# Transformer block with mLSTM, differential attention and routed expert feed-forward

A Trainium2 kernel in Tile, and a series of changes to it. Each change is traced through the code, then its result is given.

The kernel normalises and projects 16 blocks of 128 tokens, runs mLSTM and differential attention over four heads, then projects the result and routes each token to experts through a table in DRAM. In the expert phase, pool `mo` holds the token and intermediate tiles in SBUF and pool `pm` the PSUM tiles; `expert` is traced for three cases by token count (`second` is 0, `M` or `P`). GpSimd gathers token rows into `xg0` or `xg1`, TensorE transposes and multiplies them, ScalarE and VectorE split operands into high and low float32r parts, and `emit` scatters the scaled result into `out` with an accumulating DMA. Experts with more than 256 tokens are finished by a closing dynamic loop. Semaphores and slot releases are generated from the recorded reads and writes of each tile.

## The inputs

The reference program's inputs, by name, type and shape:

~~~text
x: float32 [1, 2048, 1024]
norm1_w: float32 [1, 1024]
w_in: float32 [1, 1024, 3592]
b_igate: float32 [1, 4]
b_fgate: float32 [1, 4]
conv_w: float32 [1, 4, 1024]
conv_b: float32 [1, 1024]
m_norm_w: float32 [1, 128]
q_norm_w: float32 [1, 64]
k_norm_w: float32 [1, 64]
lambda_q1: float32 [1, 64]
lambda_k1: float32 [1, 64]
lambda_q2: float32 [1, 64]
lambda_k2: float32 [1, 64]
a_norm_w: float32 [1, 128]
w_out: float32 [1, 1024, 1024]
norm2_w: float32 [1, 1024]
w_group: float32 [1, 1024, 4]
b_group: float32 [1, 4]
w_expert: float32 [1, 1024, 32]
b_expert: float32 [1, 32]
w_gate: float32 [1, 32, 1024, 512]
w_up: float32 [1, 32, 1024, 512]
w_down: float32 [1, 32, 512, 1024]
~~~

## The kernel

This version passes the check below. Parts that the changes do not touch are left out, as marked.

~~~python
import math
import concourse.bass as bass
import concourse.tile as tile
from concourse import mybir
from concourse.bass import ds
F32 = mybir.dt.float32
F32R = mybir.dt.float32r
BF16 = mybir.dt.bfloat16
I32 = mybir.dt.int32
U32 = mybir.dt.uint32
AF = mybir.ActivationFunctionType
OP = mybir.AluOpType
AX = mybir.AxisListType
PSUM = bass.MemoryType.PSUM
DRAM = bass.MemoryType.DRAM
S, D = 2048, 1024
P = 128
NB = S // P
DC = D // P
H = 4
HD = 128
NE = 32
NG = 4
EPG = 8
DE = 512
EPS = 1e-6
LAMBDA_INIT = 0.8 - 0.6 * math.exp(-0.3 * 0)
C_MV, C_MO, C_MI, C_MF, C_AQ, C_AK, C_AV = 1024, 1536, 2048, 2052, 2056, 2568, 3080
IN_COLS = 3592
WA = 1544
SLOTS = 2048
OROWS = S + P
RING = 4
RAWS = 11
EARLY = 6
TH = 4
EM = 6
XN = (2, 4)
S1 = (0, 2, 5)
AHEAD = 3
M = P // 2
NEG = -1e30
def block_kernel(tc, a, out):
    nc = tc.nc
    V, A, G, T = nc.vector, nc.scalar, nc.gpsimd, nc.tensor
    def split_h(dst, src, scale=1.0):
        return A.activation(dst, src, AF.Copy, scale=scale)
    def split_l(dst, src, h, scale=None):
        if scale is None:
            return V.tensor_tensor(dst, src, h.bitcast(F32), OP.subtract)
        else:
            return V.scalar_tensor_tensor(dst, src, scale, h.bitcast(F32), op0=OP.mult, op1=OP.subtract)
    def rsqrt(pool, src, scale, bias, nm):
        n = src.shape[1]
        z = pool.tile([P, n], F32, name=nm + "z", tag=nm + "z")
        V.tensor_scalar(z, src, scale, bias, op0=OP.mult, op1=OP.add)
        y = pool.tile([P, n], F32, name=nm + "y", tag=nm + "y")
        V.tensor_scalar(y.bitcast(I32), z.bitcast(I32), -0.5, float(0x5F3759DF), op0=OP.mult, op1=OP.add)
        V.tensor_scalar(z, z, -0.5, None, op0=OP.mult)
        t = pool.tile([P, n], F32, name=nm + "t", tag=nm + "t")
# ... lines 61 to 69 left out
    def mm3(ps, xh, xl, wh, wl, start, stop):
        T.matmul(ps, xh, wh, start=start, stop=False)
        T.matmul(ps, xh, wl, start=False, stop=False)
        T.matmul(ps, xl, wh, start=False, stop=stop)
    def bcast(ap, n):
        return bass.AP(tensor=ap.tensor, offset=ap.offset, ap=[[0, P], [1, n]])
    def cols(ap, n):
        return bass.AP(tensor=ap.tensor, offset=ap.offset, ap=[[1, P], [P, n]])
    x, w_in = a["x"][0], a["w_in"][0]
    with tc.tile_pool(name="const", bufs=1) as cp, tc.tile_pool(name="dram", bufs=1, space=DRAM) as dp:
        hT_d = dp.tile([NB, P, 2, DC, P], F32, name="hT_d")
        q_d = dp.tile([H, 4, 2, 2, 64, 512], F32, name="q_d")
        k_d = dp.tile([H, 4, 2, 2, 64, 512], F32, name="k_d")
        v_d = dp.tile([S, 512], F32, name="v_d")
        cat_d = dp.tile([S, D], F32, name="cat_d")
        vrow_d = dp.tile([H * NB, P], F32, name="vrow_d")
        h2_d = dp.tile([S, D], F32, name="h2_d")
        tb_d = dp.tile([NE * SLOTS, 4], F32, name="tb_d")
        ident = cp.tile([P, P], F32, name="ident")
        before = cp.tile([P, P], BF16, name="before")
        onesb = cp.tile([P, P], BF16, name="onesb")
        nw = cp.tile([P, 2], F32, name="nw")
        cnt = cp.tile([P, NE], F32, name="cnt")
        cnti = cp.tile([1, 3 * NE + 1], I32, name="cnti")
        ids_at, n_at, n_of, n_max = 0, NE, 2 * NE, 3 * NE
        eid = {}
        keep = tc.tile_pool(name="keep", bufs=1, side="right")
        hs0 = keep.__enter__().tile([P, 2, 2, DC, P], F32R, name="hs0")
        front = tc.tile_pool(name="front", bufs=1, side="right")
        c1 = front.__enter__()
        cmask = c1.tile([P, P], F32, name="cmask")
        with tc.tile_pool(name="iota", bufs=1) as tp:
            jp = tp.tile([P, P], I32, name="jp")
# ... lines 103 to 107 left out
        qm = c1.tile([1, P], BF16, name="qm")
        V.memset(qm, 0.0)
        V.memset(qm[:, 0:64], NEG)
        km = c1.tile([1, P], BF16, name="km")
        V.memset(km, 0.0)
        V.memset(km[:, 64:128], 1.0)
        ones64 = c1.tile([64, P], F32, name="ones64")
        V.memset(ones64, 1.0)
        n1c = c1.tile([P, DC], F32, name="n1c")
        G.dma_start(n1c, cols(a["norm1_w"], DC))
        qw = c1.tile([P, 2], F32, name="qw")
        gb = c1.tile([P, 2, H], F32, name="gb")
        cw = c1.tile([P, 4, 2 * H], F32, name="cw")
        cb = c1.tile([P, 2 * H], F32, name="cb")
        neglam = c1.tile([P, 1], F32, name="neglam")
# ... lines 123 to 128 left out
        def after(later, earlier):
            tc.add_manual_dep(later.ins, earlier.ins.name,
                              mybir.DependencyInfo(mybir.DependencyClass.NoSync, mybir.DependencyReason.DATA),
                              reason="issue order")
        def later(ins):
            after(ins, mark["POOL"])
        def late_constants():
# ... lines 136 to 141 left out
            with tc.tile_pool(name="lam", bufs=1) as lp:
                lam4 = lp.tile([P, 4, 64], F32, name="lam4")
                for j, nm in enumerate(("lambda_q1", "lambda_k1", "lambda_q2", "lambda_k2")):
                    later(G.dma_start(lam4[:, j, :], bcast(a[nm], 64)))
                lprod = lp.tile([P, 2, 64], F32, name="lprod")
                V.tensor_tensor(lprod, lam4[:, 0:4:2, :], lam4[:, 1:4:2, :], OP.mult)
                lsum = lp.tile([P, 2], F32, name="lsum")
# ... lines 149 to 151 left out
        def fill_table():
            with tc.tile_pool(name="fill", bufs=1) as fp:
                ft = fp.tile([P, P, 4], F32, name="ft")
# ... lines 155 to 160 left out
                zt = fp.tile([P, 256], F32, name="zt")
# ... lines 162 to 164 left out
        gcol = c1.tile([P, 2, H, NB], F32, name="gcol")
        ring_a = tc.tile_pool(name="ring_a", bufs=1, reuse_waits="tile")
        wp = ring_a.__enter__()
        R4 = [wp.tile([P, 2048], F32, name="R0")]
        H4 = [wp.tile([P, 2048], F32R, name=f"H{j}") for j in range(2)]
        L4 = [wp.tile([P, 2048], F32R, name=f"L{j}") for j in range(2)]
        his, los, raws = [], [], []
        def halves(lst, t):
            lst += [t[:, k * 1024:(k + 1) * 1024].rearrange("p (c n) -> p c n", c=4) for k in range(2)]
# ... lines 174 to 177 left out
        def load_w(r, part):
            st = raws[part % 2]
            if r == H:
                after(nc.sync.dma_start(st, a["w_out"][0, part * P:(part + 1) * P, :].rearrange("p (c n) -> p c n", c=4)),
                      mark["SP"])
                return
            k, d = part // 2, part % 2 * 4
            for j, c0 in enumerate(((0, 512), (C_MV, C_MO))[k]):
                after(nc.sync.dma_start(st[:, :, j * P:(j + 1) * P],
                                        w_in[d * P:(d + 4) * P, c0 + r * P:c0 + (r + 1) * P]
                                        .rearrange("(c p) n -> p c n", p=P)), mark["SP"])
        def split_w(r, part):
            j = part if r == H else (r % 2 * 2 + part // 2) * 2 + part % 2
            after(split_h(his[j], raws[part % 2]), mark["ACT"])
            after(split_l(los[j], raws[part % 2], his[j]), mark["DVE"])
        with tc.tile_pool(name="wa", bufs=1) as wap, tc.tile_pool(name="sa", bufs=2) as sx, \
                tc.tile_pool(name="pa", bufs=1, space=PSUM) as pp:
            order = list(range(2, NB)) + [0, 1]
            XB = {}
            def load_x(p):
                XB[p] = sx.tile([P, D], F32, name="xt")
                mark["SP"] = nc.sync.dma_start(XB[p], x[order[p] * P:(order[p] + 1) * P, :])
            def norm_block(p):
                xt = XB[p]
                sq = sx.tile([P, D], BF16, name="sq", bufs=1)
                ss = sx.tile([P, 1], F32, name="ss")
# ... lines 204 to 206 left out
                for hf in range(2):
                    pt = pp.tile([P, 4, P], F32, name="pt", bufs=2)
# ... lines 209 to 217 left out
            wh = wap.tile([P, DC, WA], F32R, name="wh")
            wl = wap.tile([P, DC, WA], F32R, name="wl")
            pieces = [(0, C_AQ, 512), (512, C_AK, 512), (1280, C_MI, 4), (1540, C_MF, 4), (1024, C_AV, 256),
                      (1284, C_AV + 256, 256)]
            with tc.tile_pool(name="wst", bufs=4, reuse_waits="tile") as sp:
                for dst, src, n in pieces:
                    k = 2 if n > 4 else DC
                    for d in range(0, DC, k):
                        st = sp.tile([P, k, n], F32, name="wst", tag="wst")
# ... lines 227 to 233 left out
            sa2 = tc.tile_pool(name="sa2", bufs=2, reuse_waits="tile")
            sp = sa2.__enter__()
            for p in range(NB):
# ... lines 237 to 244 left out
                def proj(c0, n, nm):
                    ps = pp.tile([P, 512], F32, name=nm)
                    for d in range(DC):
                        mm3(ps[:, :n], ht[:, 0, d, :], ht[:, 1, d, :], wh[:, d, c0:c0 + n], wl[:, d, c0:c0 + n],
                            d == 0, d == DC - 1)
                    return ps
                if b == 0:
                    qkT = [sp.tile([P, 2, H, 256], F32R, name=f"qkT{j}", bufs=1) for j in range(2)]
                sq2 = sp.tile([P, 2, 512], F32, name="sq2", bufs=1)
                s2 = sp.tile([P, 16], F32, name="s2")
                qn = sp.tile([P, 2, 512], F32, name="qn")
# ... lines 256 to 264 left out
                vt = sp.tile([P, 512], F32, name="vt")
# ... lines 266 to 270 left out
                for j in range(2):
                    pt = pp.tile([P, 4, P], F32, name="pt2", bufs=2)
# ... lines 273 to 284 left out
                if p == 0:
                    one = sp.tile([P, 1], F32, name="one", bufs=1)
# ... lines 287 to 295 left out
        ring_c = tc.tile_pool(name="ring_c", bufs=1, reuse_waits="tile")
        wp = ring_c.__enter__()
        for j in range(2, 4):
            H4.append(wp.tile([P, 2048], F32R, name=f"H{j}"))
            L4.append(wp.tile([P, 2048], F32R, name=f"L{j}"))
            halves(his, H4[j])
            halves(los, L4[j])
        HC = H * NB
        rr = tc.tile_pool(name="rr", bufs=2, reuse_waits="tile")
        sp = rr.__enter__()
        pr_ = tc.tile_pool(name="pr", bufs=1, space=PSUM, reuse_waits="tile")
        pp = pr_.__enter__()
        vrow = c1.tile([HC, P], F32, name="vrow")
        ucol = c1.tile([P, HC], F32, name="ucol")
        ecol = c1.tile([P, HC], F32, name="ecol")
        icol = c1.tile([P, HC], F32, name="icol")
        dcol = c1.tile([P, HC], F32, name="dcol")
        def small(p, n):
            t = pp.tile([P, 512], F32, name="w", bufs=3)
            return t[:p, :n]
        gt = {}
        def g_tile(nm, p=HC, n=P):
            gt[nm] = sp.tile([p, n], F32, name="g_" + nm, bufs=1)
            return gt[nm]
# ... lines 320 to 336 left out
        def gates_b():
            er = sp.tile([1, 2, HC], F32, name="g_er", bufs=1)
# ... lines 339 to 342 left out
            mr = sp.tile([1, H, NB + 1], F32, name="g_mr", bufs=1)
# ... lines 344 to 363 left out
        def gates_d(j):
            if j < 3:
                nm, dst = (("ur", ucol), ("em", ecol), ("ir", icol))[j]
                pt = small(P, HC)
                T.transpose(pt, gt[nm], ident[:HC, :HC])
            else:
                dst = dcol
                pt = small(P, HC)
                T.matmul(pt, ones64, gt["dg"], start=True, stop=True)
            V.tensor_copy(dst, pt)
        W, HS, QT, KT, VA, SIL, BLK, UN, CST = {}, {}, {}, {}, {}, {}, {}, {}, {}
        raw_prev = {}
        def w_of(r, k):
            j = r % 2 * 2 + k
            return (H4[j].rearrange("p (d n) -> p d n", d=DC), L4[j].rearrange("p (d n) -> p d n", d=DC))
        def load_hs(U):
            if U >= 32:
                return
            u = U % 8
            HS[U] = sp.tile([P, 2, 2, DC, P], F32R, name="hs1", bufs=1) if U % 2 else hs0
            for b in range(2):
                G.dma_start(HS[U][:, b], hT_d[2 * u + b])
        def load_qt(U):
            if U >= 32:
                return
            r, u = divmod(U, 8)
            QT[U] = sp.tile([P, 2, 2, 256], F32R, name="qt")
            for hl in range(2):
                for o in range(2):
                    G.dma_start(QT[U][hl * 64:(hl + 1) * 64, o],
                                q_d[r, u // 2, hl ^ o, :, :, u % 2 * 256:(u % 2 + 1) * 256].rearrange("m d t -> d m t"))
        def load_kv(B):
            if B >= 16:
                return
            r, sb = divmod(B, 4)
            KT[B] = sp.tile([P, 2, 512], F32R, name="kt", bufs=5)
            for hl in range(2):
                G.dma_start(KT[B][hl * 64:(hl + 1) * 64], k_d[r, sb, hl].rearrange("m d t -> d m t"))
            VA[B] = sp.tile([P, 4, HD], F32, name="va", bufs=5)
            nc.sync.dma_start(VA[B], v_d[sb * 512:(sb + 1) * 512, r * P:(r + 1) * P].rearrange("(b p) e -> p b e", p=P))
        def qk_atoms(U, j):
            r, u = divmod(U, 8)
            box = {}
            def mms(d0):
                wh, wl = w_of(r, 0)
                if d0 == 0:
                    box["ps"] = pp.tile([P, 512], F32, name="w", bufs=3)
# ... lines 411 to 417 left out
                if d0 == DC - 2:
                    c = j * H + r
                    raw = sp.tile([P, 3 + 256], F32, name=f"raw{j}")
# ... lines 421 to 426 left out
                    if j == 0:
                        SIL[U] = sp.tile([P, 2, 256], F32, name="sil")
                    t = sp.tile([P, 256], F32, name="cv")
# ... lines 430 to 436 left out
        def unit(U):
            if U not in UN:
                UN[U] = {n: sp.tile([P, 2, HD + x], F32, name=n) for n, x in (("mst", 0), ("ast", 0), ("num", 1), ("tho", 0))}
                UN[U]["nrm"] = sp.tile([P, 4], F32, name="nrm")
            return UN[U]
        def vo_atoms(g):
# ... lines 443 to 445 left out
            def mms(d0):
                wh, wl = w_of(r, 1)
                if d0 == 0:
                    box["ps"] = pp.tile([P, 512], F32, name="w", bufs=3)
# ... lines 450 to 452 left out
                if d0 == DC - 2:
                    v1 = sp.tile([P, HD + 1], F32, name="v1")
# ... lines 455 to 459 left out
        def score_atoms(g):
# ... lines 461 to 463 left out
            B = BLK.setdefault(g, {})
            width = [512 if c < sb else (b + 1) * P for c in range(nch)]
            def score(m, c):
                if m == 0 and c == 0:
                    B["mx"] = sp.tile([P, 2, 4], F32, name="mx")
                    B["nm"] = sp.tile([P, 2], F32, name="nm")
                    B["rs"] = sp.tile([P, 2, 4], F32, name="rs")
                    B["rt"] = sp.tile([P, 2], F32, name="rt")
                    B["rv"] = sp.tile([P, 2], F32, name="rv", bufs=3)
                    B["cc"] = sp.tile([P, 1], F32, name="cc")
                if c == 0:
                    B["p", m] = sp.tile([P, S], F32, name="prob", bufs=3)
                n = width[c]
                ps = pp.tile([P, 512], F32, name="sc", bufs=5)
# ... lines 478 to 497 left out
        def combine_atoms(g):
            i = g % NB
            sb, b = divmod(i, 4)
            B = BLK[g]
            def fin():
                V.tensor_reduce(B["rt"], B["rs"][:, :, :sb + 1], axis=AX.X, op=OP.add)
                V.reciprocal(B["rv"], B["rt"])
                V.scalar_tensor_tensor(B["cc"], B["rt"][:, 0:1], neglam, B["rv"][:, 1:2], op0=OP.mult, op1=OP.mult)
            def comb(c):
                s0 = slice(c * 512, c * 512 + (512 if c < sb else (b + 1) * P))
                p0, p1 = B["p", 0], B["p", 1]
                mark["DVE"] = V.scalar_tensor_tensor(p0[:, s0], p1[:, s0], B["cc"], p0[:, s0], op0=OP.mult, op1=OP.add)
            return [fin] + [lambda c=c: comb(c) for c in range(sb + 1)]
        def pv_atoms(g):
# ... lines 512 to 514 left out
            B = BLK[g]
            nb = [4 if c < sb else b + 1 for c in range(nch)]
            def turn(c):
                pt = pp.tile([P, 512], F32, name="w", bufs=3)
# ... lines 519 to 521 left out
                aT = sp.tile([P, 512], F32, name="aT", bufs=3)
# ... lines 523 to 527 left out
            def pv(c):
                if c == 0:
                    B["po"] = pp.tile([P, 512], F32, name="w", bufs=3)
# ... lines 531 to 534 left out
                if c == nch - 1:
                    un = unit(g // 2)
                    A.activation(un["ast"][:, g % 2, :], po, AF.Copy, scale=B["rv"][:, 0:1])
                    sqa = sp.tile([P, HD], BF16, name="sqa", bufs=1)
# ... lines 539 to 543 left out
        def ml_atoms(g):
            r, i = divmod(g, NB)
            hc, U, b = g, g // 2, g % 2
            B = BLK.setdefault(g, {})
            def qT():
                return SIL[U][:, 0, b * P:(b + 1) * P]
            def kT():
                return SIL[U][:, 1, b * P:(b + 1) * P]
            def decay():
                vb = sp.tile([P, P], F32, name="vb", bufs=3)
                nc.sync.dma_start(vb, bass.AP(tensor=vrow_d.tensor, offset=vrow_d.offset + hc * P, ap=[[0, P], [1, P]]))
                G.tensor_tensor(vb, vb, cmask, OP.add)
                A.activation(vb, vb, AF.Exp, bias=ucol[:, hc:hc + 1])
                B["dT"] = vb
            def smat():
                ps = pp.tile([P, 512], F32, name="w", bufs=3)
                T.matmul(ps[:, :P], kT(), qT(), start=True, stop=True)
                T.transpose(ps[:, P:2 * P], kT(), ident)
                B["sT"] = sp.tile([P, P], F32, name="sT")
                V.tensor_tensor(B["sT"], ps[:, :P], B["dT"], OP.mult)
                B["kw"] = sp.tile([P, HD], F32, name="kw")
                A.activation(B["kw"], ps[:, P:2 * P], AF.Copy, scale=B["dT"][:, P - 1:P])
            def products():
                ps = pp.tile([P, 512], F32, name="w", bufs=3)
                w = HD + 1
                if i > 0:
                    T.matmul(ps[:, :w], qT(), CST[g - 1], start=True, stop=True)
                if i < NB - 1:
                    T.matmul(ps[:, w:2 * w], B["kw"], B["v1"], start=True, stop=True)
                T.matmul(ps[:, 2 * w:3 * w], B["sT"], B["v1"], start=True, stop=True)
                if i < NB - 1:
                    CST[g] = sp.tile([P, w], F32, name="Cst")
                    if i == 0:
                        V.tensor_copy(CST[g], ps[:, w:2 * w])
                    else:
                        V.scalar_tensor_tensor(CST[g], CST[g - 1], dcol[:, hc:hc + 1], ps[:, w:2 * w],
                                               op0=OP.mult, op1=OP.add)
                num = unit(U)["num"][:, b, :]
                if i == 0:
                    V.tensor_copy(num, ps[:, 2 * w:3 * w])
                else:
                    bq = sp.tile([P, w], F32, name="bq")
                    A.activation(bq, ps[:, :w], AF.Copy, scale=icol[:, hc:hc + 1])
                    V.tensor_tensor(num, ps[:, 2 * w:3 * w], bq, OP.add)
            return [decay, smat, products]
        def norms(U):
# ... lines 590 to 594 left out
            dd = sp.tile([P, 2], F32, name="dd")
# ... lines 596 to 601 left out
            for b in range(2):
                sqa = sp.tile([P, HD], BF16, name="sqa", bufs=1)
# ... lines 604 to 609 left out
        def spread(atoms, lo, hi, k):
            n = len(atoms)
            return [(lo + (hi - lo) * (j + 0.5) / n, k, j, f) for j, f in enumerate(atoms)]
# ... lines 613 to 631 left out
        NS = H * NB
        def split_cat(ch, pt, hf):
            split_h(ch[:, 0], pt, nw[:, hf:hf + 1])
            split_l(ch[:, 1], pt, ch[:, 0], nw[:, hf:hf + 1])
        def first_cat():
            first["ct"] = sp.tile([P, S], F32, name="prob", bufs=3)
            nc.sync.dma_start(first["ct"][:, :D], cat_d[0:P, :])
        def turn_cat():
            for hf in range(2):
                pt = pp.tile([P, 512], F32, name="w", bufs=3)
                for j in range(4):
                    T.transpose(pt[:, j * P:(j + 1) * P], first["ct"][:, (hf * 4 + j) * P:(hf * 4 + j + 1) * P], ident)
                split_cat(hs0[:, 0, :, hf * 4:hf * 4 + 4, :], pt.rearrange("p (j n) -> p j n", j=4), hf)
        first = {}
        for g in range(NS):
            r, i = divmod(g, NB)
            U = g // 2
# ... lines 649 to 688 left out
        ring_b = tc.tile_pool(name="ring_b", bufs=1, reuse_waits="tile")
        wp = ring_b.__enter__()
        R4 += [wp.tile([P, 2048], F32, name=f"R{j}") for j in range(1, EARLY)]
        H4 += [wp.tile([P, 2048], F32R, name=f"H{j}") for j in range(4, RING)]
        L4 += [wp.tile([P, 2048], F32R, name=f"L{j}") for j in range(4, RING)]
# ... lines 694 to 704 left out
        def load_next(k, queue=nc.sync):
            i, j = divmod(k - 4, 6)
            if i == 0:
                load(k, j, a["w_gate"][0, 0], a["w_up"][0, 0], a["w_down"][0, 0], queue)
            elif i < NE:
                load(k, j, *(a[w][0, ds(eid[i], 1)].rearrange("o k n -> (o k) n") for w in ("w_gate", "w_up", "w_down")), queue)
        def split(k, half):
            c = slice(half * 1024, (half + 1) * 1024)
            raw, hi, lo = R4[(k - 4) % RAWS][:, c], H4[k % RING][:, c], L4[k % RING][:, c]
            split_h(hi, raw)
            split_l(lo, raw, hi)
        def ready(e, j0, j1):
            if e < NE:
                for j in range(j0, j1):
                    split(4 + 6 * e + j // 2, j % 2)
        def done(e, j):
            load_next(4 + 6 * e + j + RAWS)
        with tc.tile_pool(name="oo", bufs=2, reuse_waits="tile") as sp, \
                tc.tile_pool(name="po", bufs=1, space=PSUM, reuse_waits="tile") as pp:
            NL = 8 + NE
            CT, XT, CH, RT = {}, {}, {}, {}
            def fetch_block(i):
                rows = slice(i * P, (i + 1) * P)
                if i > 0:
                    CT[i] = sp.tile([P, D], F32, name="ct", bufs=1)
                    nc.sync.dma_start(CT[i], cat_d[rows, :])
                XT[i] = sp.tile([P, D], F32, name="xt")
                nc.sync.dma_start(XT[i], x[rows, :])
            def turn_block(i, hf):
                pt = pp.tile([P, 4, P], F32, name="pt", bufs=2)
                for j in range(4):
                    T.transpose(pt[:, j, :], CT[i][:, (hf * 4 + j) * P:(hf * 4 + j + 1) * P], ident)
                ch = hs0[:, i % 2, :, hf * 4:hf * 4 + 4, :]
                split_cat(ch, pt, hf)
                CH[i, hf] = ch
# ... lines 740 to 743 left out
            n2b = sp.tile([P, D], F32, name="n2b", bufs=1)
            nc.sync.dma_start(n2b, bcast(a["norm2_w"], D))
            n2c = sp.tile([P, DC], F32, name="n2c", bufs=1)
            nc.sync.dma_start(n2c, cols(a["norm2_w"], DC))
            wr = sp.tile([P, DC, NL], F32, name="wr", bufs=1)
# ... lines 749 to 751 left out
            rb = sp.tile([P, NL], F32, name="rb", bufs=1)
# ... lines 753 to 755 left out
            io32 = sp.tile([P, NE], F32, name="io32", bufs=1)
            G.iota(io32, pattern=[[1, NE]], base=0, channel_multiplier=0, allow_small_or_imprecise_dtypes=True)
            base = sp.tile([P, NE], F32, name="base", bufs=1)
            G.iota(base, pattern=[[SLOTS, NE]], base=0, channel_multiplier=0, allow_small_or_imprecise_dtypes=True)
            m3 = sp.tile([NE, 3, NE], F32, name="m3", bufs=1)
            pcol = sp.tile([NE, 3], F32, name="pcol", bufs=1)
# ... lines 762 to 768 left out
            ones32 = sp.tile([NE, NE], F32, name="ones32", bufs=1)
# ... lines 770 to 772 left out
            def finish_block(i, py):
                rows = slice(i * P, (i + 1) * P)
                x2 = XT[i]
                for n in range(2):
                    V.tensor_tensor(x2[:, n * 512:(n + 1) * 512], py[n], x2[:, n * 512:(n + 1) * 512], OP.add)
                nc.sync.dma_start(out[rows, :], x2)
                R = RT[i] = {"h2": sp.tile([P, D], F32, name="h2", bufs=1), "ss": sp.tile([P, 1], F32, name="ss")}
                A.activation(R["h2"], x2, AF.Square, accum_out=R["ss"])
                R["ry"] = rsqrt(sp, R["ss"], 1.0 / D, EPS, "r2")
            def turn_x2(i, hf):
                R = RT[i]
                pt = pp.tile([P, 4, P], F32, name="pt", bufs=2)
                for j in range(4):
                    T.transpose(pt[:, j, :], XT[i][:, (hf * 4 + j) * P:(hf * 4 + j + 1) * P], ident)
                hT = sp.tile([P, 4, P], F32, name="hT")
                A.activation(hT, pt, AF.Copy)
                R["hT", hf] = hT
            def normed(i):
                R = RT[i]
                V.scalar_tensor_tensor(R["h2"], XT[i], R["ry"], n2b, op0=OP.mult, op1=OP.mult)
                nc.sync.dma_start(h2_d[i * P:(i + 1) * P, :], R["h2"])
            def route_a(i):
                R = RT[i]
                ps = pp.tile([P, NL], F32, name="pl")
                for d in range(DC):
                    T.matmul(ps, R["hT", d // 4][:, d % 4, :], wr[:, d, :], start=d == 0, stop=d == DC - 1)
                lg = sp.tile([P, NL], F32, name="lg")
                V.scalar_tensor_tensor(lg, ps, R["ry"], rb, op0=OP.mult, op1=OP.add)
                mg = sp.tile([P, 8], F32, name="mg")
                V.max(mg, lg[:, 0:8])
                xg = sp.tile([P, 8], U32, name="xg")
                V.max_index(xg, mg, lg[:, 0:8])
                sel = sp.tile([P, 4], F32, name="sel")
                V.tensor_copy(sel[:, 0:1], xg[:, 0:1])
                og = sp.tile([P, NG], F32, name="og")
                V.tensor_scalar(og, io32[:, :NG], sel[:, 0:1], None, op0=OP.is_equal)
                em = sp.tile([P, NG, EPG], F32, name="em")
                V.tensor_tensor(em, lg[:, 8:].rearrange("p (g e) -> p g e", g=NG),
                                og.unsqueeze(2).to_broadcast([P, NG, EPG]), OP.mult)
                el = sp.tile([P, EPG], F32, name="el")
                V.tensor_reduce(el, em.rearrange("p g e -> p e g"), axis=AX.X, op=OP.add)
                me = sp.tile([P, 8], F32, name="me")
                V.max(me, el)
                xe = sp.tile([P, 8], U32, name="xe")
# ... lines 817 to 819 left out
                eid = sp.tile([P, 2], F32, name="eid")
                V.tensor_scalar(eid, sel[:, 1:3], sel[:, 0:1], None, op0=OP.add)
                oh = sp.tile([P, 2, NE], F32, name="oh")
                for j in range(2):
                    V.tensor_scalar(oh[:, j, :], io32, eid[:, j:j + 1], None, op0=OP.is_equal)
                ohb = sp.tile([P, NE], BF16, name="ohb")
                V.tensor_tensor(ohb, oh[:, 0, :], oh[:, 1, :], OP.add)
                R.update(oh=oh, ohb=ohb)
                wg = sp.tile([P, 8], F32, name="wg")
                V.tensor_scalar(wg[:, 0:1], mg[:, 0:1], -1.0, None, op0=OP.mult)
                V.tensor_scalar(wg[:, 2:3], me[:, 0:1], -1.0, None, op0=OP.mult)
                eg = sp.tile([P, NG], F32, name="eg")
# ... lines 832 to 834 left out
            def route_b(i):
                R = RT[i]
                oh, wg = R["oh"], R["wg"]
                pr = pp.tile([P, 2, NE], F32, name="prk")
# ... lines 839 to 842 left out
                en = sp.tile([P, 2, 4], F32, name="en")
# ... lines 844 to 848 left out
                at = sp.tile([P, NE], F32, name="at")
# ... lines 850 to 852 left out
                pos = sp.tile([P, 2], F32, name="pos")
                V.tensor_reduce(pos, oh, axis=AX.X, op=OP.add)
                posi = sp.tile([P, 2], I32, name="posi")
# ... lines 856 to 860 left out
            for i in range(NB):
# ... lines 862 to 866 left out
                py = [pp.tile([P, 512], F32, name=f"pj{n}", bufs=2) for n in range(2)]
                for d in range(DC):
                    ch = CH[i, d // 4]
                    for n in range(2):
                        c = slice(2 * n, 2 * n + 2)
                        mm3(py[n], ch[:, 0, d % 4, :], ch[:, 1, d % 4, :], his[d][:, c, :], los[d][:, c, :],
                            d == 0, d == DC - 1)
                    if i > 0:
# ... lines 875 to 882 left out
                    if i + 1 < NB and d in (4, 6):
                        turn_block(i + 1, d // 2 - 2)
                finish_block(i, py)
            i = NB - 1
            for hf in range(2):
# ... lines 888 to 892 left out
            t3 = sp.tile([NE, 3, NE], F32, name="t3", bufs=1)
            V.scalar_tensor_tensor(t3, cnt[:NE, None, :].to_broadcast([NE, 3, NE]), float(P), m3, op0=OP.is_gt, op1=OP.mult)
            oc = sp.tile([NE, 8], F32, name="oc", bufs=1)
# ... lines 896 to 902 left out
            o1 = sp.tile([NE, NE], F32, name="o1", bufs=1)
            V.tensor_scalar(o1, ident[:NE, :NE], key, None, op0=OP.mult)
            kr = pp.tile([P, 2, NE], F32, name="prk")
# ... lines 906 to 911 left out
            kr = pp.tile([P, 2, NE], F32, name="prk")
# ... lines 913 to 915 left out
            mc = sp.tile([1, 1], F32, name="mc")
# ... lines 917 to 922 left out
        with tc.tile_pool(name="mo", bufs=2, reuse_waits="tile") as sp, \
                tc.tile_pool(name="pm", bufs=1, space=PSUM, reuse_waits="tile") as pp:
            R4 += [sp.tile([P, 2048], F32, name=f"R{j}", bufs=1) for j in range(EARLY, RAWS)]
            xg0 = sp.tile([P, D], F32, name="xg0", bufs=1)
            xg1 = sp.tile([P, D], F32, name="xg1", bufs=1)
            half = sp.tile([P, 1], F32, name="half", bufs=1)
            V.memset(xg0, 0.0)
            V.memset(xg1, 0.0)
            V.memset(half[:M], 0.0)
            V.memset(half[M:], 1.0)
            IX = {}
            def fetch_slots(i):
                if i < NE:
                    if i:
                        eid[i] = nc.values_load(cnti[:1, ids_at + i:ids_at + i + 1], engines=(mybir.EngineType.SP, mybir.EngineType.Activation)[:2 if i < 3 else 1], min_val=0,
                                                max_val=NE - 1, skip_runtime_bounds_check_because="a place's expert")
                    IX[i] = sp.tile([P, 2, 4], F32, name="ix2", bufs=AHEAD + 2)
                    e = eid[i] if i else 0
                    nc.sync.dma_start(IX[i], tb_d[ds(e * SLOTS, 2 * P), :].rearrange("(k p) c -> p k c", p=P))
            def gather(ix, xg):
                G.indirect_dma_start(out=xg, out_offset=None, in_=h2_d,
                                     in_offset=bass.IndirectOffsetOnAxis(ap=ix[:, 0:1].bitcast(I32), axis=0),
                                     bounds_check=S - 1, oob_is_err=False)
            def new_xT():
                return sp.tile([P, 2, DC, P], F32R, name="xT")
            def turn(xT, xg, hfs=(0, 1)):
                n = xT.shape[3]
                for hf in hfs:
                    pt = pp.tile([P, 4, P], F32, name="pt", bufs=2)
                    for j in range(4):
                        T.transpose(pt[:, j, :n], xg[:, (hf * 4 + j) * P:(hf * 4 + j + 1) * P], ident[:n, :n])
                    h = slice(hf * 4, hf * 4 + 4)
                    split_h(xT[:, 0, h, :], pt[:, :, :n])
                    split_l(xT[:, 1, h, :], pt[:, :, :n], xT[:, 0, h, :])
            def products(xT, kx, w, c):
                k, o = w
                wh, wl = H4[k % RING][:, o:o + 512], L4[k % RING][:, o:o + 512]
                return ((xT[:, 0, kx, c], wh), (xT[:, 0, kx, c], wl), (xT[:, 1, kx, c], wh))
            def hidden(pgu, n):
                th = sp.tile([P, n], F32, name=f"th{n}", tag=f"th{n}")
                A.activation(th, pgu[:, :n], AF.Tanh, scale=0.5)
                V.scalar_tensor_tensor(th, th, 1.0, pgu[:, :n], op0=OP.add, op1=OP.mult)
                V.tensor_tensor(th, pgu[:, n:2 * n], th, OP.mult)
                return th
            def up_w(k0, c, d):
                return k0 + 2 * c + d // 4, d % 4 * 512
            def down_w(k0, n, f):
                return k0 + 4 + f // 2, f % 2 * 1024 + n * 512
            def ffn1(xT, k0, c, stage=lambda d: None):
                pgu = new_pgu()
                for d in range(DC):
                    for m, (l, r) in enumerate(products(xT, d, up_w(k0, c, d), slice(0, P))):
                        T.matmul(pgu, l, r, start=d == 0 and m == 0, stop=d == DC - 1 and m == 2)
                    stage(d)
                return hidden(pgu, 256)
            def turn_h(th, hT, c):
                n = th.shape[1] // P
                pt = pp.tile([P, 4, P], F32, name="pt", bufs=2)
                for j in range(n):
                    T.transpose(pt[:, j, :], th[:, j * P:(j + 1) * P], ident)
                b = slice(c * n, c * n + n)
                split_h(hT[:, 0, b, :], pt[:, 0:n, :])
                split_l(hT[:, 1, b, :], pt[:, 0:n, :], hT[:, 0, b, :])
            def new_pgu():
                return pp.tile([P, 512], F32, name="pgu", bufs=2)
            def new_py():
                return [pp.tile([P, 512], F32, name=f"py{n}", bufs=2) for n in range(2)]
            def new_hT():
                return sp.tile([P, 2, 4, P], F32R, name="hT", bufs=1)
            def ffn2(py, k0, hT, f):
                for n in range(2):
                    for m, (l, r) in enumerate(products(hT, f, down_w(k0, n, f), slice(0, P))):
                        T.matmul(py[n], l, r, start=f == 0 and m == 0, stop=f == 3 and m == 2)
            def emit(py, ix):
                y = sp.tile([P, D], F32, name="y")
                for n in range(2):
                    A.activation(y[:, n * 512:(n + 1) * 512], py[n], AF.Copy, scale=ix[:, 1:2])
                G.indirect_dma_start(out=out, out_offset=bass.IndirectOffsetOnAxis(ap=ix[:, 2:3].bitcast(I32), axis=0),
                                     in_=y, in_offset=None, compute_op=OP.add)
            out2 = out.rearrange("r (h c) -> (r h) c", h=2)
            def half_ffn1(xT, k0, c):
                pgu = new_pgu()
                for d in range(DC):
                    k, o = up_w(k0, c, d)
                    w = R4[(k - 4) % RAWS][:, o:o + 512].rearrange("p (m n) -> p m n", m=2)
                    for q in range(2):
                        T.matmul(pgu[q * M:(q + 1) * M, :2 * P], xT[:, d, :], w[:, :, q * P:(q + 1) * P],
                                 start=d == 0, stop=d == DC - 1, skip_group_check=True)
                return hidden(pgu, P)
            def half_turn_x(xT, xg):
                for hf in range(2):
                    pt = pp.tile([P, 4, P], F32, name="pt", bufs=2)
                    for j in range(4):
                        T.transpose(pt[:, j, :M], xg[:M, (hf * 4 + j) * P:(hf * 4 + j + 1) * P], ident[:M, :M])
                    A.activation(xT[:, hf * 4:hf * 4 + 4, :], pt[:, :, :M], AF.Copy)
            def half_turn_h(th, hT, c):
                pt = pp.tile([P, 4, P], F32, name="pt", bufs=2)
                T.transpose(pt[:, 0, :], th, ident)
                A.activation(hT[:, c, :], pt[:, 0, :], AF.Copy)
            def half_ffn2(py, k0, hT):
                for f in range(4):
                    for n in range(2):
                        k, o = down_w(k0, n, f)
                        T.matmul(py[n * M:(n + 1) * M], hT[:, f // 2, f % 2 * M:(f % 2 + 1) * M],
                                 R4[(k - 4) % RAWS][:, o:o + 512], start=f == 0, stop=f == 3, skip_group_check=True)
            def half_emit(py, ix):
                to = sp.tile([P, 1], I32, name="to", bufs=1)
                G.tensor_scalar(to, ix[:, 2:3].bitcast(I32), 2.0, half, op0=OP.mult, op1=OP.add)
                y = sp.tile([P, 512], F32, name="yh", bufs=1)
                A.activation(y, py, AF.Copy, scale=ix[:, 1:2])
                G.indirect_dma_start(out=out2, out_offset=bass.IndirectOffsetOnAxis(ap=to, axis=0),
                                     in_=y, in_offset=None, compute_op=OP.add)
            def expert(e, second, xT, xTn, py, before):
                k0 = 4 + 6 * e
                raw = second == M
                hT = new_hT()
                if second == P:
                    xT1 = sp.tile([P, 2, DC, P], F32R, name="xT1", bufs=1)
                    hT1 = xT1[:, :, :4, :]
                    gather(IX[e][:, 1], xg1)
                if raw:
                    hT1 = sp.tile([P, 2, P], F32, name="hH", bufs=1)
                    xT1 = sp.tile([P, DC, M], F32, name="xH", bufs=1)
                    gather(IX[e][:M, 1], xg1[:M])
                    ixm = sp.tile([P, 4], F32, name="ixm", bufs=1)
                    for k in range(2):
                        nc.sync.dma_start(ixm[k * M:(k + 1) * M], tb_d[ds((eid[e] if e else 0) * SLOTS + P, M), :])
                def stage0(d):
                    if d % 2 == 0:
                        j = 4 + d // 2
                        ready(e, j, j + 1)
                    if d == EM and before:
                        emit(*before)
                    if d in XN:
                        next_x(XN.index(d))
                def stage1(d):
                    if second != P and d in S1:
                        j = 8 + S1.index(d)
                        ready(e, j, j + 1)
                    if d == TH:
                        turn_h(t0, hT, 0)
                    if d == 6 and raw:
                        half_turn_x(xT1, xg1)
                    if d == 6 and second == P:
                        turn(xT1, xg1)
                def next_x(hf):
                    if xTn is not None:
                        turn(xTn, xg0, (hf,))
                        if hf and e + 2 < NE:
                            gather(IX[e + 2][:, 0], xg0)
                t0 = ffn1(xT, k0, 0, stage0)
                t1 = ffn1(xT, k0, 1, stage1)
                if second != P:
                    ready(e, 8 + len(S1), 12)
                if raw:
                    s0 = half_ffn1(xT1, k0, 0)
                    turn_h(t1, hT, 1)
                    s1 = half_ffn1(xT1, k0, 1)
                    half_turn_h(s0, hT1, 0)
                if second == P:
                    s0 = ffn1(xT1, k0, 0)
                    turn_h(t1, hT, 1)
                    s1 = ffn1(xT1, k0, 1, lambda d: d % 2 == 0 and ready(e, 8 + d // 2, 9 + d // 2))
                    turn_h(s0, hT1, 0)
                ffn2(py, k0, hT, 0)
                if not second:
                    turn_h(t1, hT, 1)
                ready(e + 1, 0, 1)
                if raw:
                    half_turn_h(s1, hT1, 1)
                    ps = new_pgu()
                    half_ffn2(ps, k0, hT1)
                if second == P:
                    turn_h(s1, hT1, 1)
                    ps = [new_pgu() for _ in range(2)]
                    for f in range(4):
                        ffn2(ps, k0, hT1, f)
                ready(e + 1, 1, 2)
                ffn2(py, k0, hT, 1)
                ready(e + 1, 2, 3)
                if raw:
                    half_emit(ps, ixm)
                if second == P:
                    emit(ps, IX[e][:, 1])
                ffn2(py, k0, hT, 2)
                ready(e + 1, 3, 4)
                ffn2(py, k0, hT, 3)
            why = "counts of 2048 tokens"
            for i in range(AHEAD):
                fetch_slots(i)
            gather(IX[0][:, 0], xg1)
            gather(IX[1][:, 0], xg0)
            xT = new_xT()
            ready(0, 0, 4)
            turn(xT, xg1)
            for k in range(4 + EARLY, 4 + RAWS):
                load_next(k, nc.scalar)
            before = None
            for e in range(NE):
                fetch_slots(e + AHEAD)
                n = nc.values_load(cnti[:1, n_at + e:n_at + e + 1], min_val=0, max_val=S, skip_runtime_bounds_check_because=why)
                py = new_py()
                xTn = new_xT() if e + 1 < NE else None
                with tc.If(n > P) as some:
                    with tc.If(n > P + M) as many:
                        expert(e, P, xT, xTn, py, before)
                    with many.Else():
                        expert(e, M, xT, xTn, py, before)
                with some.Else():
                    expert(e, 0, xT, xTn, py, before)
                xT, before = xTn, (py, IX[e][:, 0])
                for j in range(6):
                    done(e, j)
            emit(*before)
            sched.__exit__(None, None, None)
            n = nc.values_load(cnti[:1, n_max:], min_val=0, max_val=S, skip_runtime_bounds_check_because=why)
            with tc.If(n > 2 * P):
                with tc.For_i(0, NE, 1) as e:
                    ne = nc.values_load(cnti[:1, ds(n_of + e, 1)], min_val=0, max_val=S, skip_runtime_bounds_check_because=why)
                    with tc.If(ne > 2 * P):
                        with tc.For_i(2 * P, ne, P) as s0:
                            ix = sp.tile([P, 4], F32, name="ix")
                            nc.sync.dma_start(ix, tb_d[ds(e * SLOTS + s0, P), :])
                            gather(ix, xg0)
                            w = [a[k][0, ds(e, 1)].rearrange("o k n -> (o k) n") for k in ("w_gate", "w_up", "w_down")]
                            for j in range(6):
                                load(j, j, *w)
                            hT, py = new_hT(), new_py()
                            xT = new_xT()
                            turn(xT, xg0)
                            for c in range(3):
                                for j in range(4):
                                    split(2 * c + j // 2, j % 2)
                                if c < 2:
                                    turn_h(ffn1(xT, 0, c), hT, c)
                            for f in range(4):
                                ffn2(py, 0, hT, f)
                            emit(py, ix)
        ring_b.__exit__(None, None, None)
        ring_c.__exit__(None, None, None)
        ring_a.__exit__(None, None, None)
_INS = ["x", "norm1_w", "w_in", "b_igate", "b_fgate", "conv_w", "conv_b", "m_norm_w", "q_norm_w", "k_norm_w",
        "lambda_q1", "lambda_k1", "lambda_q2", "lambda_k2", "a_norm_w", "w_out", "norm2_w", "w_group", "b_group",
        "w_expert", "b_expert", "w_gate", "w_up", "w_down"]
def kernel(**inputs):
# ... lines 1168 to 1172 left out
    for name in _INS:
        arr = np.ascontiguousarray(inputs[name])
        arrays[name] = arr
        aps[name] = nc.dram_tensor(name, arr.shape, mybir.dt.from_np(arr.dtype), kind="ExternalInput").ap()
    out = nc.dram_tensor("out", (OROWS, D), F32, kind="ExternalOutput").ap()
# ... lines 1178 to 1182 left out
~~~

## The check

Each version is built for the chip and then run in the instruction-level simulator with its race detector on. The run must end, and the outputs must be finite and agree with the reference within bounds. A version can fail by a data race (a PSUM bank conflict among them), a semaphore race, a deadlock, NaN or inf, wrong values, a read of memory that it has not written, or a refusal by the build. The simulator fills memory that was never written with NaN and refuses most reads of bytes that still belong to an earlier tile. Tile gives a tile its slot at its first write; tiles of one tag take their slots in the order in which the code first writes them, while other ready work may be reordered; a deadlock over slots is found when the kernel is built.

## Change 1, to the kernel above

~~~diff
--- before.py
+++ after.py
@@ -994,7 +994,7 @@
                     for m, (l, r) in enumerate(products(hT, f, down_w(k0, n, f), slice(0, P))):
                         T.matmul(py[n], l, r, start=f == 0 and m == 0, stop=f == 3 and m == 2)
             def emit(py, ix):
-                y = sp.tile([P, D], F32, name="y")
+                y = sp.tile([P, D], F32, name="y", bufs=1)
                 for n in range(2):
                     A.activation(y[:, n * 512:(n + 1) * 512], py[n], AF.Copy, scale=ix[:, 1:2])
                 G.indirect_dma_start(out=out, out_offset=bass.IndirectOffsetOnAxis(ap=ix[:, 2:3].bitcast(I32), axis=0),
@@ -1037,8 +1037,7 @@
                 raw = second == M
                 hT = new_hT()
                 if second == P:
-                    xT1 = sp.tile([P, 2, DC, P], F32R, name="xT1", bufs=1)
-                    hT1 = xT1[:, :, :4, :]
+                    hT1, xT1 = new_hT(), sp.tile([P, 2, DC, P], F32R, name="xT1", bufs=1)
                     gather(IX[e][:, 1], xg1)
                 if raw:
                     hT1 = sp.tile([P, 2, P], F32, name="hH", bufs=1)
~~~

The change gives `y` in `emit` one slot instead of two, and makes `hT1` a separate `new_hT()` tile instead of a view of `xT1` when `second == P`. Two things are to be checked: whether the single `hT` slot can be released by `hT` before `turn_h(s0, hT1, 0)` first writes `hT1`, and whether `y`'s scatter completes before the next `emit` rewrites its slot.

`hT` is first written by `turn_h(t0, hT, 0)` at `d == TH`, which takes the only slot of its tag. It is read by `ffn2(py, k0, hT, f)` for f = 0 to 3, so the slot comes back after `ffn2(py, k0, hT, 3)`. With `second == P`, `hT1` is another tile of that tag, first written by `turn_h(s0, hT1, 0)`, which stands ahead of all four reads.

The circle then closes. The `split_h` inside `turn_h(s0, hT1, 0)` needs a slot; one exists and `hT` holds it. The reads of `hT` for f = 1 to 3 stand behind the loop `ffn2(ps, k0, hT1, f)` on TensorE, whose instructions are kept in the order written, because the expert phase runs inside `tc.manual_schedule()`. That loop reads `hT1`, which is still waiting for its first write.

`y` adds no circle: the scatter in `emit(*before)` needs nothing from the next `emit`, which waits for its completion. Two `hT` tiles must live together on one slot, so the build deadlocks.

Verdict: it deadlocks.

Result: the version deadlocked.

~~~text
DeadlockException: Deadlock detected!
Tile hT_18125 (needed by I-18306, InstActivation from kernel.py::47) is waiting for a slot of tag 'hT' (without tag= or offset=, a tile's tag is its name) of pool 'mo' (bufs=1); all of that tag's slots are held by hT_18124.
If the tiles on a line above must be live at the same time, raise bufs= for their tag or give some of them another tag.
  line 1177, in kernel: with tile.TileContext(nc) as tc:
~~~

## Change 2, to the kernel above

~~~diff
--- before.py
+++ after.py
@@ -988,13 +988,14 @@
             def new_py():
                 return [pp.tile([P, 512], F32, name=f"py{n}", bufs=2) for n in range(2)]
             def new_hT():
-                return sp.tile([P, 2, 4, P], F32R, name="hT", bufs=1)
+                return sp.tile([P, 2, 4, P], F32R, name="hT")
             def ffn2(py, k0, hT, f):
                 for n in range(2):
                     for m, (l, r) in enumerate(products(hT, f, down_w(k0, n, f), slice(0, P))):
                         T.matmul(py[n], l, r, start=f == 0 and m == 0, stop=f == 3 and m == 2)
-            def emit(py, ix):
-                y = sp.tile([P, D], F32, name="y")
+            def emit(py, ix, y=None):
+                if y is None:
+                    y = sp.tile([P, D], F32, name="y", bufs=1)
                 for n in range(2):
                     A.activation(y[:, n * 512:(n + 1) * 512], py[n], AF.Copy, scale=ix[:, 1:2])
                 G.indirect_dma_start(out=out, out_offset=bass.IndirectOffsetOnAxis(ap=ix[:, 2:3].bitcast(I32), axis=0),
@@ -1037,8 +1038,7 @@
                 raw = second == M
                 hT = new_hT()
                 if second == P:
-                    xT1 = sp.tile([P, 2, DC, P], F32R, name="xT1", bufs=1)
-                    hT1 = xT1[:, :, :4, :]
+                    hT1, xT1 = new_hT(), sp.tile([P, 2, DC, P], F32R, name="xT1", bufs=1)
                     gather(IX[e][:, 1], xg1)
                 if raw:
                     hT1 = sp.tile([P, 2, P], F32, name="hH", bufs=1)
@@ -1103,7 +1103,7 @@
                 if raw:
                     half_emit(ps, ixm)
                 if second == P:
-                    emit(ps, IX[e][:, 1])
+                    emit(ps, IX[e][:, 1], xg1)
                 ffn2(py, k0, hT, 2)
                 ready(e + 1, 3, 4)
                 ffn2(py, k0, hT, 3)
~~~

The change gives `hT` two slots and the default `y` one, makes `hT1` its own `new_hT()` tile, and has the second block's `emit` stage its output in `xg1`. Two things are to be checked: whether `hT` and `hT1` can hold slots together in every expert, and whether `xg1` has no pending reader when `emit` writes it and suits the later `gather` that refills it.

`hT` lives from `turn_h(t0, hT, 0)` to `ffn2(py, k0, hT, 3)`, and `hT1` from `turn_h(s0, hT1, 0)` to the fourth `ffn2(ps, k0, hT1, f)`. An expert therefore has at most two tiles of the tag live, against the pool's `bufs=2`. All these reads lie in one call of `expert` and need nothing of the next, so both slots come back. One `hT` is 2·4·128·4 = 4096 bytes per partition, and so is one `y`: a slot gained and a slot dropped leave `mo` at its size.

`xg1` is filled by `gather(IX[e][:, 1], xg1)` and read by the eight transposes of `turn(xT1, xg1)`. `ps` comes from `hT1`, that from `s0` and `s1`, and those from all eight chunks of `xT1`, so the eight reads are over when `emit` writes `xg1`. The next `gather` into it waits for the scatter's completion. A row skipped as out of bounds keeps a finite older value, as leftover gathered rows and the zeros of `V.memset(xg1, 0.0)` also were, and each output row depends on its own row alone.

Verdict: it passes the check.

Result: the version passed the check.

## Change 3, to the kernel above

~~~diff
--- before.py
+++ after.py
@@ -993,8 +993,9 @@
                 for n in range(2):
                     for m, (l, r) in enumerate(products(hT, f, down_w(k0, n, f), slice(0, P))):
                         T.matmul(py[n], l, r, start=f == 0 and m == 0, stop=f == 3 and m == 2)
-            def emit(py, ix):
-                y = sp.tile([P, D], F32, name="y")
+            def emit(py, ix, y=None):
+                if y is None:
+                    y = sp.tile([P, D], F32, name="y", bufs=1)
                 for n in range(2):
                     A.activation(y[:, n * 512:(n + 1) * 512], py[n], AF.Copy, scale=ix[:, 1:2])
                 G.indirect_dma_start(out=out, out_offset=bass.IndirectOffsetOnAxis(ap=ix[:, 2:3].bitcast(I32), axis=0),
~~~

The change adds an optional `y` argument to `emit`, which no caller passes, and gives the tile allocated by default one slot instead of two. Two things are to be checked: whether the scatter from `emit(*before)` has finished reading `y` before `emit(ps, IX[e][:, 1])` writes the same slot, and whether that slot can always be released across the `tc.If` branches and the closing loop.

`emit(*before)` runs in `stage0` at `d == EM`: two activations fill the halves of `y`, then the indirect DMA reads it. `emit(ps, IX[e][:, 1])` comes later in the same branch, and its first activation is the first write of the next `y`. The single slot is released only when every accessor of the earlier `y` is done, the DMA included. That wait is on the DMA's completion count, where only the full 16 means that all engines have finished (the Trainium skill, "DMA: Bandwidth & Descriptors"). No byte is rewritten while the scatter still reads it.

For the release, each `y` has one chain: two activations, one scatter, end. No instruction reads two `y` tiles, and the scatter needs nothing that a later `emit` produces. With `second` equal to 0 or `M` a branch uses at most one `y`, since `half_emit` has its own `yh`. The `emit(*before)` after the expert loop and each trip of the closing loop also use one. The slot always returns, and the pool shrinks by 4096 bytes per partition.

Verdict: it passes the check.

Result: the version passed the check.

## Change 4, on top of change 2

~~~diff
--- before.py
+++ after.py
@@ -1038,7 +1038,8 @@
                 raw = second == M
                 hT = new_hT()
                 if second == P:
-                    hT1, xT1 = new_hT(), sp.tile([P, 2, DC, P], F32R, name="xT1", bufs=1)
+                    xT1 = sp.tile([P, 2, DC, P], F32R, name="xT1", bufs=1)
+                    hT1 = xT1[:, :, :4, :]
                     gather(IX[e][:, 1], xg1)
                 if raw:
                     hT1 = sp.tile([P, 2, P], F32, name="hH", bufs=1)
~~~

The change makes `hT1` a view of the first four chunks of `xT1` again instead of a separate `new_hT()` tile, leaving `hT` with two slots. Two things are to be checked: whether every matmul reading `xT1` in the two `ffn1` calls precedes the writes of `turn_h` into `hT1`, and whether the two `hT` slots rotate correctly with one `hT` tile per expert.

`ffn1(xT1, k0, 0)` and the second `ffn1` on `xT1` each issue 24 matmuls, three for each of eight chunks, and both calls stand before `turn_h(s0, hT1, 0)`. That call writes chunks 0 and 1 of `xT1`, and `turn_h(s1, hT1, 1)` writes chunks 2 and 3. Since `hT1` is a view, these writes are recorded on `xT1` and wait for those of the 48 matmuls that read the chunks they overwrite. The work inside the second call, `ready(e, 8 + d // 2, 9 + d // 2)`, writes only the weight ring. No operand is overwritten early, and `xT1` stays live until the last `ffn2(ps, k0, hT1, f)`.

Each traced call of `expert` now first-writes one `hT`, at `turn_h(t0, hT, 0)`, and last reads it in `ffn2(py, k0, hT, 3)`. Two slots hold the tile in use and the preceding one, whose reads need nothing from the current expert. The closing loop also uses one `hT` per trip. Slot counts stay at two `hT` and one `y`, 4096 bytes each, so `mo` keeps the size it has in the version it starts from.

Verdict: it passes the check.

Result: the version passed the check.

## Change 5, on top of change 2

~~~diff
--- before.py
+++ after.py
@@ -1103,7 +1103,7 @@
                 if raw:
                     half_emit(ps, ixm)
                 if second == P:
-                    emit(ps, IX[e][:, 1], xg1)
+                    emit(ps, IX[e][:, 1])
                 ffn2(py, k0, hT, 2)
                 ready(e + 1, 3, 4)
                 ffn2(py, k0, hT, 3)
~~~

The change makes the second block's `emit` allocate `y` from its single-slot tag instead of writing its output into `xg1`. Two things are to be checked: whether the scatter of `y` from `emit(*before)` can finish before `emit(ps, IX[e][:, 1])` first writes the next `y`, and whether the two `hT` slots let `hT` and `hT1` be live together until their last `ffn2`.

`emit(*before)` writes its `y` at `d == EM` of the first `ffn1`, and its scatter reads that tile. `emit(ps, IX[e][:, 1])` follows three further `ffn1` calls and the four `ffn2` calls on `ps`. Its first activation takes the only `y` slot, so it waits for the scatter's completion. That scatter needs its own `y` and `ix` and produces into `out`; it waits for nothing made by the later `emit`. The slot returns, the second `y` is written whole in two halves of 512 columns, and `xg1` is left to `gather` and the transposes.

`hT` holds a slot from `turn_h(t0, hT, 0)` to `ffn2(py, k0, hT, 3)`, and `hT1` from `turn_h(s0, hT1, 0)` to the fourth `ffn2(ps, k0, hT1, f)`. These spans overlap, which takes two slots, and the pool's `bufs=2` supplies two. All `hT` and `hT1` tiles of the preceding expert have their last `ffn2` in that expert's own call, so none of them keeps a slot. The pool's tags and slot counts equal those of the version it starts from, so it still fits.

Verdict: it passes the check.

Result: the version passed the check.
